# Rework of the first sequence's norm/transpose schedule into groups of four tiles, with retimed weight conversion pacing

A Trainium2 kernel in raw Bass for eight cores, reviewed for correctness before it was run.

## The reference

~~~python
import jax, jax.numpy as jnp
from jax import lax
import numpy as np
D_MODEL = 2048
BATCH = 16
SEQ = 2048
DEPTH = 1
HEAD_DIM = 128
ATTN_PATTERNS = ((128, 1), (512, 4), (2048, 16))
N_GROUPS = len(ATTN_PATTERNS)
HEADS_PER_GROUP = 4
ATTN_QKV = N_GROUPS * HEADS_PER_GROUP * HEAD_DIM
ATTN_OUT = HEADS_PER_GROUP * HEAD_DIM
BLK = 128
CONV_WIDTH = 1024
CONV_K = 3
MEM_LEN = 256
MEM_HEADS = 4
MEM_HEAD_DIM = 256
MEM_W = MEM_HEADS * MEM_HEAD_DIM
N_BRANCH = 3
EPS = 1e-6
SPLIT_SIZES = (ATTN_QKV, ATTN_QKV, ATTN_QKV, ATTN_OUT,
               CONV_WIDTH, CONV_WIDTH, CONV_WIDTH, CONV_WIDTH,
               MEM_W, MEM_W, N_BRANCH * D_MODEL)
IN_COLS = int(sum(SPLIT_SIZES))
SPLIT_IDX = [int(i) for i in np.cumsum(SPLIT_SIZES)[:-1]]
kernel_name = "hybrid_dilated_attn_shortconv_memory_gated_merge"
def rms_norm(t, g):
    tf = t.astype(jnp.float32)
    y = tf * lax.rsqrt(jnp.mean(tf * tf, axis=-1, keepdims=True) + EPS) * g.astype(jnp.float32)
    return y.astype(t.dtype)
def banded_causal_attn(q, k, v, span):
    N, L, H, E = q.shape
    nb = -(-L // BLK)
    pad = nb * BLK - L
    q = jnp.pad(q, ((0, 0), (0, pad), (0, 0), (0, 0)))
    k = jnp.pad(k, ((0, 0), (BLK, pad), (0, 0), (0, 0)))
    v = jnp.pad(v, ((0, 0), (BLK, pad), (0, 0), (0, 0)))
    qb = q.reshape(N, nb, BLK, H, E)
    def two_blocks(t):
        t = t.reshape(N, nb + 1, BLK, H, E)
        return jnp.concatenate([t[:, :-1], t[:, 1:]], axis=2)
    kb, vb = two_blocks(k), two_blocks(v)
    s = jnp.einsum('nbqhe,nbkhe->nbhqk', qb.astype(jnp.float32), kb.astype(jnp.float32)) * (E ** -0.5)
    qpos = jnp.arange(BLK)[:, None] + BLK
    kpos = jnp.arange(2 * BLK)[None, :]
    rel = qpos - kpos
    band = (rel >= 0) & (rel <= span)
    valid = (jnp.arange(nb)[:, None] * BLK + kpos - BLK) >= 0
    mask = band[None] & valid[:, None, :]
    s = jnp.where(mask[None, :, None], s, -jnp.inf)
    m = jnp.max(s, axis=-1, keepdims=True)
    p = jnp.exp(s - m)
    den = jnp.sum(p, axis=-1, keepdims=True)
    o = jnp.einsum('nbhqk,nbkhe->nbqhe', p / den, vb.astype(jnp.float32))
    lse = (m + jnp.log(den))[..., 0]
    o = o.reshape(N, nb * BLK, H, E)[:, :L]
    lse = lse.transpose(0, 1, 3, 2).reshape(N, nb * BLK, H)[:, :L]
    return o, lse
def dilated_causal_attn(q, k, v, window, dilation):
    B, S, H, E = q.shape
    L = S // dilation
    def to_classes(t):
        return t.reshape(B, L, dilation, H, E).transpose(0, 2, 1, 3, 4).reshape(B * dilation, L, H, E)
    o, lse = banded_causal_attn(to_classes(q), to_classes(k), to_classes(v), window // dilation)
    o = o.reshape(B, dilation, L, H, E).transpose(0, 2, 1, 3, 4).reshape(B, S, H, E)
    lse = lse.reshape(B, dilation, L, H).transpose(0, 2, 1, 3).reshape(B, S, H)
    return o, lse
def setup_inputs(seed: int = 0) -> dict:
    key = jax.random.key(seed)
    ks = jax.random.split(key, 16)
    f32 = jnp.float32
    def w(k, shape, fan_in):
        return jax.random.normal(k, shape, f32) * (fan_in ** -0.5)
    def gain(k, shape):
        return 1.0 + 0.02 * jax.random.normal(k, shape, f32)
    return {
        "x": jax.random.normal(ks[0], (BATCH, SEQ, D_MODEL), f32),
        "mem": jax.random.normal(ks[1], (BATCH, MEM_LEN, D_MODEL), f32),
        "norm_g": gain(ks[2], (D_MODEL,)),
        "mem_norm_g": gain(ks[3], (D_MODEL,)),
        "w_in": w(ks[4], (D_MODEL, IN_COLS), D_MODEL),
        "attn_q_norm": gain(ks[5], (N_GROUPS, HEAD_DIM)),
        "attn_k_norm": gain(ks[6], (N_GROUPS, HEAD_DIM)),
        "conv_w": w(ks[7], (CONV_K, CONV_WIDTH), CONV_K),
        "mem_w_kv": w(ks[8], (D_MODEL, 2 * MEM_W), D_MODEL),
        "mem_q_norm": gain(ks[9], (MEM_HEAD_DIM,)),
        "mem_k_norm": gain(ks[10], (MEM_HEAD_DIM,)),
        "w_br_attn": w(ks[11], (ATTN_OUT, D_MODEL), ATTN_OUT),
        "w_br_conv": w(ks[12], (CONV_WIDTH, D_MODEL), CONV_WIDTH),
        "w_br_mem": w(ks[13], (MEM_W, D_MODEL), MEM_W),
        "w_out": w(ks[14], (D_MODEL, D_MODEL), D_MODEL),
    }
def reference(x, mem, norm_g, mem_norm_g, w_in, attn_q_norm, attn_k_norm, conv_w,
              mem_w_kv, mem_q_norm, mem_k_norm, w_br_attn, w_br_conv, w_br_mem, w_out):
    B, S, D = x.shape
    for _layer in range(DEPTH):
        h = rms_norm(x, norm_g)
        proj = jnp.einsum('bsd,dc->bsc', h, w_in)
        (q, k, v, z_attn, conv_b, conv_c, conv_v, z_conv,
         mem_q, z_mem, gates) = jnp.split(proj, SPLIT_IDX, axis=-1)
        q = q.reshape(B, S, N_GROUPS, HEADS_PER_GROUP, HEAD_DIM)
        k = k.reshape(B, S, N_GROUPS, HEADS_PER_GROUP, HEAD_DIM)
        v = v.reshape(B, S, N_GROUPS, HEADS_PER_GROUP, HEAD_DIM)
        outs, lses = [], []
        for g, (window, dilation) in enumerate(ATTN_PATTERNS):
            qg = rms_norm(q[:, :, g], attn_q_norm[g])
            kg = rms_norm(k[:, :, g], attn_k_norm[g])
            o, lse = dilated_causal_attn(qg, kg, v[:, :, g], window, dilation)
            outs.append(o)
            lses.append(lse)
        alpha = jax.nn.softmax(jnp.stack(lses, axis=0), axis=0)
        a = jnp.sum(alpha[..., None] * jnp.stack(outs, axis=0), axis=0)
        a = a.reshape(B, S, ATTN_OUT).astype(x.dtype) * jax.nn.silu(z_attn)
        u = conv_c * conv_v
        y = sum(conv_w[j] * jnp.pad(u, ((0, 0), (j, 0), (0, 0)))[:, :S] for j in range(CONV_K))
        c = conv_b * y * jax.nn.silu(z_conv)
        mh = rms_norm(mem, mem_norm_g)
        mkv = jnp.einsum('bmd,dc->bmc', mh, mem_w_kv)
        mk, mv = jnp.split(mkv, 2, axis=-1)
        M = mem.shape[1]
        mq = rms_norm(mem_q.reshape(B, S, MEM_HEADS, MEM_HEAD_DIM), mem_q_norm)
        mk = rms_norm(mk.reshape(B, M, MEM_HEADS, MEM_HEAD_DIM), mem_k_norm)
        mv = mv.reshape(B, M, MEM_HEADS, MEM_HEAD_DIM)
        ms = jnp.einsum('bshe,bmhe->bhsm', mq.astype(jnp.float32), mk.astype(jnp.float32)) * (MEM_HEAD_DIM ** -0.5)
        mp = jax.nn.softmax(ms, axis=-1)
        mo = jnp.einsum('bhsm,bmhe->bshe', mp, mv.astype(jnp.float32))
        mo = mo.reshape(B, S, MEM_W).astype(x.dtype) * jax.nn.silu(z_mem)
        gt = jax.nn.sigmoid(gates.astype(jnp.float32).reshape(B, S, N_BRANCH, D)).astype(x.dtype)
        merged = (gt[:, :, 0] * jnp.einsum('bsc,cd->bsd', a, w_br_attn)
                  + gt[:, :, 1] * jnp.einsum('bsc,cd->bsd', c, w_br_conv)
                  + gt[:, :, 2] * jnp.einsum('bsc,cd->bsd', mo, w_br_mem))
        x = x + jnp.einsum('bsd,de->bse', merged, w_out)
    return x
~~~

## The kernel before

This version passed the check below.

Parts that the change does not touch are left out, as marked.

~~~python
import contextlib
import numpy as np
import ml_dtypes
import concourse.bass as bass
import concourse.mybir as mybir
from concourse.bass_utils import run_bass_kernel_spmd
F32 = mybir.dt.float32
BF16 = mybir.dt.bfloat16
AF = mybir.ActivationFunctionType
ALU = mybir.AluOpType
S = 2048
D = 2048
NKC = 16
INC = 17408
EPS = 1e-6
NW = 6
DEPTH = NW - 1
C_Q, C_K, C_V, C_ZA = 0, 1536, 3072, 4608
C_CB, C_CC, C_CV, C_CZ = 5120, 6144, 7168, 8192
C_MQ, C_MZ, C_G = 9216, 10240, 11264
DIL = (1, 4, 16)
class _Op:
# ... lines 23 to 35 left out
class Prog:
    ENGS = ("pe", "act", "dve", "pool", "sp")
# ... lines 38 to 40 left out
    def op(self, eng, fn, reads=(), writes=()):
# ... lines 42 to 44 left out
        o.eng, o.fn, o.reads, o.writes, o.is_dma = eng, fn, _parts(reads), _parts(writes), False
        o.token = None
        o.pre = None
        self.ops.append(o)
    def dma(self, eng, fn, chan, reads=(), writes=()):
# ... lines 50 to 55 left out
        R = len(chan.sems)
        o.token = (chan.sems[n % R], 16 * (n // R + 1))
        o.pre = (chan.sems[n % R], 16 * (n // R)) if n >= R else None
        self.ops.append(o)
    def analyze(self, eng_sems, epoch=4096):
# ... lines 61 to 108 left out
    def emit(self, eng_name, eng):
        waited = {}
        for o in self.ops:
            if o.eng != eng_name:
                continue
            toks = [self.ops[d].token for d in o.deps]
            if o.pre is not None:
                toks.append(o.pre)
            for sem, val in toks:
# ... lines 118 to 126 left out
def build(nseq=2, debug=False):
    nc = bass.Bass("TRN2", target_bir_lowering=False)
    def din(name, shape, dt=F32):
        return nc.dram_tensor(name, list(shape), dt, kind="ExternalInput").ap()
# ... lines 131 to 149 left out
    y = nc.dram_tensor("y", [nseq, S, D], F32, kind="ExternalOutput").ap()
    dbg = None
    if debug:
        dbg = nc.dram_tensor("dbg", [128, 36 * 2048], BF16, kind="ExternalOutput").ap()
    def dscr(name, nblk, nk):
        return nc.dram_tensor(name, [nblk, 128, nk, 128], BF16, kind="Internal").ap()
    ws = {
# ... lines 157 to 161 left out
        "out": nc.dram_tensor("ws_out", [16, 128, 4, 512], BF16, kind="Internal").ap(),
    }
    mts = nc.dram_tensor("mts", [4, 128, 16, 512], BF16, kind="Internal").ap()
# ... lines 165 to 174 left out
    with es:
        def sb(name, shape, dt):
            return es.enter_context(nc.sbuf_tensor(name, list(shape), dt))
        hT = sb("hT", [128, 16, 2048], BF16)
        bo = sb("bo", [128, 20, 2048], BF16)
        Db = sb("Db", [128, 4, 2048], BF16)
        wp = sb("wp", [128, NW, 2048], BF16)
        tmp = sb("tmp", [128, 7, 512], F32)
        ub = sb("ub", [128, 2, 514], F32)
# ... lines 184 to 189 left out
        gq = sb("gq", [128, 3], F32)
        gk = sb("gk", [128, 3], F32)
        gmq = sb("gmq", [128, 2], F32)
        gmk = sb("gmk", [128, 2], F32)
        cw = sb("cw", [128, 3, 8], F32)
        sml = sb("sml", [128, 16], F32)
        psb = [es.enter_context(nc.psum_tensor("ps%d" % i, [128, 512], F32)) for i in range(8)]
        def sem(name):
            return es.enter_context(nc.semaphore(name))
        eng_sems = {e: [sem("s_%s_%d" % (e, i)) for i in range(6)] for e in ("pe", "act", "dve", "pool")}
        eng_sems["sp"] = []
        ch_w = _Chan([sem("c_w%d" % i) for i in range(NW)])
        ch_cv = _Chan([sem("c_cv%d" % i) for i in range(8)])
        ch_x = _Chan([sem("c_x%d" % i) for i in range(4)])
        ch_st = _Chan([sem("c_st%d" % i) for i in range(4)])
        ch_n = _Chan([sem("c_n%d" % i) for i in range(4)])
        ch_m = _Chan([sem("c_m%d" % i) for i in range(4)])
        ch_c = _Chan([sem("c_c%d" % i) for i in range(4)])
        def emit_all(P, plan):
            ps_idle = list(range(8))
            def ps_alloc():
                assert ps_idle, "all psum banks live"
                return ps_idle.pop(0)
            def ps_free(i):
                assert i not in ps_idle
                ps_idle.append(i)
            def PSB(i):
                return ("ps", i)
            def T(i):
                return tmp[:, i, :]
            def TB(i):
                return tmp[:, i, :].bitcast(BF16)
            def TK(i):
                return ("tmp", i)
            def BO(j, c=None):
                return ("bo", j) if c is None else ("bo", j, c)
            def mm(out, lhsT, rhs, start, stop, reads, writes):
                P.op("pe", lambda e: e.matmul(out, lhsT, rhs, start=start, stop=stop, skip_group_check=True),
                     reads, writes)
            def act(out, in_, func, reads, writes, scale=None, bias=None, accum_out=None):
                kw = {}
                if scale is not None:
                    kw["scale"] = scale
                if bias is not None:
                    kw["bias"] = bias
                if accum_out is not None:
                    kw["accum_out"] = accum_out
                P.op("act", lambda e: e.activation(out=out, in_=in_, func=func, **kw), reads, writes)
            def tt(eng, out, in0, in1, op, reads, writes):
                P.op(eng, lambda e: e.tensor_tensor(out=out, in0=in0, in1=in1, op=op), reads, writes)
            def stt(out, in0, scalar, in1, op0, op1, reads, writes):
                P.op("dve", lambda e: e.scalar_tensor_tensor(out=out, in0=in0, scalar=scalar, in1=in1,
                                                             op0=op0, op1=op1), reads, writes)
            def ts(eng, out, in0, scalar1, op0, reads, writes):
                P.op(eng, lambda e: e.tensor_scalar(out=out, in0=in0, scalar1=scalar1, scalar2=None, op0=op0),
                     reads, writes)
            def cp(eng, out, in_, reads, writes):
                if eng == "act":
                    P.op("act", lambda e: e.activation(out=out, in_=in_, func=AF.Copy), reads, writes)
                else:
                    P.op(eng, lambda e: e.tensor_copy(out=out, in_=in_), reads, writes)
            wst = {"req": [], "issued": 0, "consumed": 0, "conv": 0, "cap": NW, "gate": []}
            CONV_AHEAD = 32
            def w_convert_upto(n):
                paced = wst["cap"] + 3 * max(0, wst["consumed"] - NW) // 2
                while wst["conv"] < min(len(plan), n, paced):
                    for (name, j) in plan[wst["conv"]]:
                        convert(name, j, wst["gate"])
                    wst["conv"] += 1
            def w_issue(n):
                desc = plan[n]
                slot = n % NW
                off = 0
                for (name, j) in desc:
                    nk = wnk[name]
                    dst = wp[:, slot, off * 128:(off + nk) * 128]
                    src = ws[name][j].rearrange("p k c -> p (k c)")
                    P.dma("sp", lambda e, dst=dst, src=src: e.dma_start(out=dst, in_=src), ch_w,
                          reads=[("ws", name, j)], writes=[("w", slot)])
                    off += nk
            def w_prefetch(limit):
                w_convert_upto(limit + CONV_AHEAD - NW)
                while wst["issued"] < min(len(plan), limit):
                    w_issue(wst["issued"])
                    wst["issued"] += 1
            def wget_group(descs, hold=0):
                descs = [tuple(d) for d in descs]
                if P.dry:
                    wst["req"].extend(descs)
                    return [(None, None)] * len(descs)
                n0 = wst["consumed"]
                assert len(descs) <= NW
                for i, d in enumerate(descs):
                    assert plan[n0 + i] == d, (n0 + i, plan[n0 + i], d)
                w_convert_upto(n0 + CONV_AHEAD)
                while wst["issued"] < min(len(plan), n0 + NW - hold):
                    w_issue(wst["issued"])
                    wst["issued"] += 1
                wst["consumed"] += len(descs)
                out = []
                for i in range(len(descs)):
                    slot = (n0 + i) % NW
                    out.append((wp[:, slot, :].rearrange("p (k c) -> p k c", c=128), ("w", slot)))
                return out
            def wget(*desc):
                return wget_group([desc])[0]
            conv_done = set()
            def convert(name, j, gate):
                if (name, j) in conv_done:
                    return
                conv_done.add((name, j))
                dst = ws[name][j]
                src = wsrc[name][j // 4, j % 4] if name == "out" else wsrc[name][j]
                P.dma("pool", lambda e: e.dma_start(out=dst, in_=src), ch_cv, reads=gate, writes=[("ws", name, j)])
            def cdma(dst, src, key):
                P.dma("sp", lambda e: e.dma_start(out=dst, in_=src, allow_slow_non_contiguous=True), ch_c, writes=[key])
            def constants():
                with nc.allow_non_contiguous_dma(reason="tiny const loads"):
                    cdma(gq[:], attn_q_norm.rearrange("g e -> e g"), "gq")
                    cdma(gk[:], attn_k_norm.rearrange("g e -> e g"), "gk")
                    cdma(m01[:], c_m01, "m01")
                    cdma(m2[:], c_m2, "m2")
                    cdma(m0[:], c_m0, "m0")
                    cdma(cw[:], conv_w.rearrange("j (c p) -> p j c", p=128), "cw")
                    cdma(gmq[:], mem_q_norm.rearrange("(e p) -> p e", p=128), "gmq")
                    cdma(gmk[:], mem_k_norm.rearrange("(e p) -> p e", p=128), "gmk")
            if not P.dry:
                cdma(ident[:], c_ident, "ident")
                P.op("dve", lambda e: e.memset(ones[:], 1.0), writes=["ones"])
            def norm_transpose(tiles, xslots, eng, first):
                nx = len(xslots)
                xs = [bo[:, k:k + 2, :].rearrange("p a b -> p (a b)").bitcast(F32) for k in xslots]
                xk = [[BO(k), BO(k + 1)] for k in xslots]
                if first:
                    gb, gbk = bo[:, 8:10, :].rearrange("p a b -> p (a b)").bitcast(F32), [BO(8), BO(9)]
                else:
                    gb, gbk = tmp[:, 0:4, :].rearrange("p a b -> p (a b)"), [TK(k) for k in range(4)]
                hb = [Db[:, 0, :], Db[:, 1, :]]
                hbk = [[("mT", k) for k in range(4)], [("mT", k) for k in range(4, 8)]]
                nt = len(tiles)
                chan = ch_n if eng == "pool" else ch_x
                def load(i):
                    src = tiles[i][0]
                    P.dma(eng, lambda e, s3=i % nx, src=src: e.dma_start(out=xs[s3], in_=src), chan, writes=xk[i % nx])
                def gain(i):
                    gvec = tiles[i][1]
                    if i == 0 or tiles[i - 1][1] is not gvec:
                        P.dma(eng, lambda e: e.dma_start(out=gb, in_=gvec.partition_broadcast(128)), chan, writes=gbk)
                def stats(i):
                    s3, s = i % nx, i % 2
                    ssq = sml[:, s:s + 1]
                    lnv = sml[:, 2 + s:3 + s]
                    rstd = sml[:, 4 + s:5 + s]
                    act(hb[s], xs[s3], AF.Square, xk[s3], hbk[s] + [("ssq", s)], accum_out=ssq)
                    act(lnv, ssq, AF.Ln, [("ssq", s)], [("lnv", s)], scale=1.0 / D, bias=EPS)
                    act(rstd, lnv, AF.Exp, [("lnv", s)], [("rstd", s)], scale=-0.5)
                def scaled(i):
                    s3, s = i % nx, i % 2
                    rstd = sml[:, 4 + s:5 + s]
                    stt(hb[s], xs[s3], rstd, gb, ALU.mult, ALU.mult, xk[s3] + gbk + [("rstd", s)], hbk[s])
                def turned(i):
                    s = i % 2
                    dstT, col, dst_keys = tiles[i][2:5]
                    for half in range(2):
                        b_ = ps_alloc()
                        pv = psb[b_][:].bitcast(BF16)
                        for q in range(8):
                            kc = half * 8 + q
                            o_ = pv[:, q * 128:(q + 1) * 128]
                            i_ = hb[s][:, kc * 128:(kc + 1) * 128]
                            P.op("pe", lambda e, o_=o_, i_=i_: e.transpose(o_, i_, ident[:]),
                                 hbk[s] + ["ident"], [PSB(b_)])
                        dst = dstT[:, half * 8:(half + 1) * 8, col:col + 128]
                        srcp = pv.rearrange("p (q t) -> p q t", t=128)
                        cp("act" if half == 0 else "dve", dst, srcp, [], [PSB(b_)] + dst_keys[half])
                        ps_free(b_)
                gain(0)
                for i in range(min(nx, nt)):
                    load(i)
                yield
                for i in range(nt + 1):
                    if i >= 1:
                        turned(i - 1)
                    if first:
                        yield
                    if i < nt:
                        if i:
                            gain(i)
                        stats(i)
                        scaled(i)
                        if i + nx < nt:
                            load(i + nx)
                    yield
            def HT(*cs):
                return [("hT", half, c) for half in range(2) for c in cs]
            def proj_fm(wv, wk, c):
                b_ = ps_alloc()
                for kc in range(NKC):
                    mm(psb[b_][:], wv[:, kc, :], hT[:, kc, c * 512:(c + 1) * 512], kc == 0, kc == NKC - 1,
                       [wk] + HT(c), [PSB(b_)])
                return b_
            def rms_a(banks, t_sq):
                sqv = TB(t_sq)
                for i, b_ in enumerate(banks):
                    act(sqv[:, i * 512:(i + 1) * 512], psb[b_][:], AF.Square, [], [PSB(b_), TK(t_sq)])
            def rms_b1(banks, t_sq):
                sqv = TB(t_sq)
                n = len(banks)
                sb_ = ps_alloc()
                for i in range(n):
                    mm(psb[sb_][:], ones[:], sqv[:, i * 512:(i + 1) * 512], i == 0, i == n - 1,
                       ["ones", TK(t_sq)], [PSB(sb_)])
                return sb_
            def rms_b2(banks, sb_, gains, outs, out_keys, ndim, t_r, view=None):
                view = view or (lambda a: a)
                act(T(t_r), psb[sb_][:], AF.Ln, [], [PSB(sb_), TK(t_r)], scale=1.0 / ndim, bias=EPS)
                ps_free(sb_)
                act(T(t_r), T(t_r), AF.Exp, [], [TK(t_r)], scale=-0.5)
                for i, b_ in enumerate(banks):
                    stt(outs[i], view(psb[b_][:]), gains[i], view(T(t_r)), ALU.mult, ALU.mult,
                        [TK(t_r)] + gains_keys, [PSB(b_)] + out_keys[i])
                    ps_free(b_)
            pend = []
            def flush_pending():
                todo = pend[:]
                del pend[:]
                for f in todo:
                    f()
            rr = {"n": 0}
            def qk_chunk(wv, wk, c, gain, dst, out_key):
                out, view = dst
                b_ = proj_fm(wv, wk, c)
                flush_pending()
                k = rr["n"] % 2
                rr["n"] += 1
                t_sq, t_r = (0, 1) if k == 0 else (5, 4)
                rms_a([b_], t_sq)
                def fin():
                    sb_ = rms_b1([b_], t_sq)
                    rms_b2([b_], sb_, [gain], [out], [out_key], 128, t_r, view)
                pend.append(fin)
            gains_keys = ["gq", "gk", "gmq", "gmk"]
            def silu_exp(zb, t):
                act(T(t), psb[zb][:], AF.Exp, [], [PSB(zb), TK(t)], scale=-1.0)
                act(T(t), T(t), AF.Ln, [], [TK(t)], bias=1.0)
                act(T(t), T(t), AF.Exp, [], [TK(t)], scale=-1.0)
            ykeys = []
            MK = [("mT", k) for k in range(4)]
            MV = [("mT", k) for k in range(4, 8)]
            def memrows(si):
                if si == 0:
                    return bo[:, 10:12, :].rearrange("p a b -> p (a b)").rearrange("p (k t) -> p k t", t=256), [BO(10), BO(11)]
                return (Db[:, 2:4, :].rearrange("p a b -> p (a b)").rearrange("p (k t) -> p k t", t=256),
                        [("mT", k) for k in range(8, 16)])
            def norms(si, xslots, eng):
                mhT, MH = memrows(si)
                tiles = [(x[si, i * 128:(i + 1) * 128, :], norm_g, hT, i * 128, [[("hT", 0, i // 4)], [("hT", 1, i // 4)]])
                         for i in range(16)]
                tiles += [(mem[si, i * 128:(i + 1) * 128, :], mem_norm_g, mhT, i * 128, [MH, MH]) for i in range(2)]
                return norm_transpose(tiles, xslots, eng, si == 0)
            for si in range(nseq):
# ... lines 451 to 503 left out
                def conv_block(j, wts):
                    (wZ, kZ), (wB, kB), (wC, kC), (wV, kV) = wts
                    for c in range(4):
# ... lines 507 to 513 left out
                        ps_free(bZ)
                        yield
                        bB = proj_fm(wB, kB, c)
                        tt("dve", T(3), psb[bB][:], T(3), ALU.mult, [], [PSB(bB), TK(3)])
                        ps_free(bB)
                        yield
                        bC = proj_fm(wC, kC, c)
                        cp("act", u[:, 2:514], psb[bC][:], [], [PSB(bC), uk])
                        ps_free(bC)
                        yield
                        bV = proj_fm(wV, kV, c)
                        tt("dve", u[:, 2:514], psb[bV][:], u[:, 2:514], ALU.mult, [], [PSB(bV), uk])
# ... lines 526 to 531 left out
                        tt("pool", bo[:, 4 + j, c * 512:(c + 1) * 512], T(2), T(3), ALU.mult, [TK(2), TK(3)],
                           [BO(4 + j)])
                        yield
                sqt, mqt = Db[:, 2, 0:1024], Db[:, 2, 1024:2048]
                pts = [Db[:, 3, 0:1024], Db[:, 3, 1024:2048]]
                MSQ, MMQ = [("mT", 8), ("mT", 9)], [("mT", 10), ("mT", 11)]
                MP = [[("mT", 12), ("mT", 13)], [("mT", 14), ("mT", 15)]]
# ... lines 539 to 571 left out
                    for e in range(2):
                        for mt in range(2):
                            mm(psb[mob[e]][:], mv[:, mt, mh * 256 + e * 128:mh * 256 + (e + 1) * 128],
                               pT[:, mt * 512:(mt + 1) * 512], mt == 0, mt == 1, MV + pk, [PSB(mob[e])])
                    act(T(1), psb[dnb][:], AF.Ln, [], [PSB(dnb), TK(1)])
                    ps_free(dnb)
                    u["mob"] = mob
                def mem_z(u):
                    u["zb"] = []
                    for e in range(2):
                        zb = proj_fm(u["wz"][e][0], u["wz"][e][1], u["c"])
                        u["zb"].append(zb)
                        act(T(2 + e), psb[zb][:], AF.Exp, [], [PSB(zb), TK(2 + e)], scale=-1.0)
                        act(T(2 + e), T(2 + e), AF.Ln, [], [TK(2 + e)], bias=1.0)
                def mem_gate(u):
                    mh, c = u["mh"], u["c"]
                    cs = slice(c * 512, (c + 1) * 512)
                    for e in range(2):
                        t = 2 + e
                        tt("dve", T(t), T(t), T(1), ALU.add, [TK(1)], [TK(t)])
                        act(T(t), T(t), AF.Exp, [], [TK(t)], scale=-1.0)
                    for e in range(2):
                        t, zb, mb = 2 + e, u["zb"][e], u["mob"][e]
                        tt("dve", T(t), psb[zb][:], T(t), ALU.mult, [], [PSB(zb), TK(t)])
                        ps_free(zb)
                        tt("dve", bo[:, 12 + mh * 2 + e, cs], psb[mb][:], T(t), ALU.mult, [TK(t)],
                           [PSB(mb), BO(12 + mh * 2 + e)])
                        ps_free(mb)
                def mem_wq(mh, hold):
                    return wget_group([[("in", (C_MQ + mh * 256 + e * 128) // 128)] for e in range(2)], hold=hold)
                MEMSTEPS = (((mem_keys, 0), (mem_keys, 1)), ((mem_keys, 2), (mem_keys, 3), (mem_vals, 0)),
                            ((mem_vals, 1),))
                def qk_dst(g, which, row, c):
                    if g == 0:
                        if which:
                            return row[:, c * 512:(c + 1) * 512], None
                        v = row[:, c * 512:(c + 1) * 512].rearrange("p (r i) -> p i r", r=4)
                        return v, lambda a: a.rearrange("p (i r) -> p i r", r=4)
                    d = DIL[g]
                    v = row.rearrange("p (r i) -> p i r", r=d)[:, c * 512 // d:(c + 1) * 512 // d, :]
                    return v, lambda a: a.rearrange("p (i r) -> p i r", r=d)
                for h in range(4):
                    if si == 0 and h:
                        for f_, k_ in MEMSTEPS[h - 1]:
                            f_(k_)
                    qT = [bo[:, 12 + g, :] for g in range(3)]
                    kT = [bo[:, 15 + g, :] for g in range(3)]
                    Vt = [v_.rearrange("p (j e) -> p j e", e=128) for v_ in (bo[:, 18, :], bo[:, 19, :], Db[:, 2, :])]
                    VK = [[BO(18)], [BO(19)], [("mT", k_) for k_ in range(8, 12)]]
                    szc = Db[:, 3, :]
                    ZK = [("mT", k_) for k_ in range(12, 16)]
                    if si == 0 and h == 0:
                        wqk = wget_group([[("in", (cb_ + g * 512) // 128)] for g in range(3) for cb_ in (C_Q, C_K)],
                                         hold=NW)
                        if not P.dry:
                            nrm = norms(0, (0, 2, 4, 6), "sp")
                            next(nrm)
                            constants()
                            for i in range(4):
                                next(nrm)
                                next(nrm)
                                w_prefetch(i + 1)
                            next(nrm)
                            for c in range(4):
                                wst["gate"] = [("hT", 1, c)]
                                wst["cap"] = NW + 1 + 3 * c
                                w_convert_upto(CONV_AHEAD)
                                for i, (wv, wk) in enumerate(wqk):
                                    g, which = i // 2, i % 2
                                    qk_chunk(wv, wk, c, (gq, gk)[which][:, g:g + 1],
                                             qk_dst(g, which, (qT, kT)[which][g], c),
                                             [BO((12, 15)[which] + g)])
                                    if c == 0:
                                        w_prefetch(min(NW, i + 5))
                                    if c == 3:
                                        w_prefetch(NW + i + 1)
                                    if 0 < i < 5:
                                        next(nrm, None)
                                    if i < 4:
                                        next(nrm, None)
                    for g in range(3):
                        for which, cbase, dst, gn, gkey in ((0, C_Q, qT[g], gq, "gq"), (1, C_K, kT[g], gk, "gk")):
                            if si == 0 and h == 0:
                                continue
                            wv, wk = wget(("in", (cbase + g * 512 + h * 128) // 128))
                            if P.dry:
                                continue
                            for c in range(4):
                                qk_chunk(wv, wk, c, gn[:, g:g + 1], qk_dst(g, which, dst, c),
                                         [BO((12 if which == 0 else 15) + g)])
                        wv, wk = wget(("in", (C_V + g * 512 + h * 128) // 128))
                        if P.dry:
                            continue
                        d = DIL[g]
                        nbg_ = 16 // d
                        for jg in range(4):
                            b_ = ps_alloc()
                            for jj in range(4):
                                j = jg * 4 + jj
                                r, blk = j // nbg_, j % nbg_
                                st = blk * 128 * d + r
                                for kc in range(NKC):
                                    mm(psb[b_][:, jj * 128:(jj + 1) * 128], hT[:, kc, st:st + 127 * d + 1:d],
                                       wv[:, kc, :], jj == 0 and kc == 0, jj == 3 and kc == NKC - 1,
                                       [wk] + HT(*((jg,) if d == 1 else (jj,) if d == 4 else range(4))), [PSB(b_)])
                            flush_pending()
                            cp("act" if jg % 2 == 0 else "dve", Vt[g][:, jg * 4:(jg + 1) * 4, :],
                               psb[b_][:].rearrange("p (j e) -> p j e", e=128), [], [PSB(b_)] + VK[g])
                            ps_free(b_)
                    wv, wk = wget(("in", (C_ZA + h * 128) // 128))
                    if P.dry:
                        convw(2 * h)
                        convw(2 * h + 1)
                        if h == 3:
                            mem_wq(0, 4)
                        continue
                    for c in range(4):
                        b_ = proj_fm(wv, wk, c)
                        flush_pending()
                        silu_exp(b_, 2 + c % 2)
                        tt("dve", szc[:, c * 512:(c + 1) * 512], psb[b_][:], T(2 + c % 2), ALU.mult, [TK(2 + c % 2)],
                           [PSB(b_)] + ZK)
                        ps_free(b_)
                    P2 = [TB(6)[:, 0:1024], pc[:]]
                    P2K = [TK(6), "pc"]
                    def as_blocks(v):
                        return v.rearrange("p (b r i) -> p b r i", r=4, i=32)
                    def fronts2():
                        out = []
                        for i in range(4):
                            sc = [(j * 128, 128, kT[2][:, r * 128:(r + 1) * 128], qT[2][:, r * 128:(r + 1) * 128])
                                  for j, r in enumerate(range(4 * i, 4 * i + 4))]
                            out.append((sc, P2[i // 2][:, (i % 2) * 512:(i % 2) * 512 + 512], P2K[i // 2], m2[:], "m2", 2))
                        return out
                    def by_class(b, r0, n):
                        return b[:, r0 * 128:(r0 + n) * 128]
                    def by_block(b, b0, n):
                        return b.rearrange("p (r b i) -> p b r i", r=4, b=4)[:, b0:b0 + n]
                    def back2(c):
                        vals, sums = [], []
# ... lines 712 to 719 left out
                    def job0(c, p_, pv_, key):
                        b0 = 4 * c + 2 * p_
                        K = lambda b: kT[0][:, b * 128:(b + 1) * 128]
                        Q = lambda b, n: by_block(qT[0][:, c * 512:(c + 1) * 512], b - 4 * c, n)
                        B = lambda b, n: lambda a: by_block(a, b, n)
# ... lines 725 to 757 left out
                    for f_ in fronts2():
                        fronts.append(f_)
                        backs.append(None)
                    for c in range(4):
                        for kind in range(4):
# ... lines 763 to 781 left out
                    def job_back(idx):
                        if backs[idx] is None:
                            return
                        c, parts, opens, closes = backs[idx]
# ... lines 786 to 788 left out
                        for pi, (vals, sums, g_) in enumerate(parts):
                            first, last = opens and pi == 0, closes and pi == len(parts) - 1
                            for i, (pos, va, rhs, key) in enumerate(vals):
                                mm(pos(psb[numb][:]), va, rhs, first and i == 0, last and i == len(vals) - 1,
                                   [key] + VK[g_], [PSB(numb)])
                            for i, (pos, rhs, key) in enumerate(sums):
                                mm(pos(psb[denb][:]), ones[:], rhs, first and i == 0, last and i == len(sums) - 1,
                                   [key, "ones"], [PSB(denb)])
                        if closes:
# ... lines 798 to 807 left out
                    NJ = len(fronts)
                    def attention():
                        for idx in range(NJ + 2):
                            if idx < NJ:
                                job_front(idx)
                            if idx >= 2:
                                job_back(idx - 2)
                            yield
                    steps = attention()
                    for j in (2 * h, 2 * h + 1):
# ... lines 818 to 820 left out
                        for n_, _ in enumerate(conv_block(j, wc)):
                            next(steps, None)
                            if j == 7 and n_ == 10:
                                prev = {"n": 0, "mh": 0, "c": 0, "wq": wqs}
# ... lines 825 to 856 left out
                if debug and si == 0 and not P.dry:
                    P.dma("sp", lambda e: e.dma_start(out=dbg[:, 0:16 * 2048], in_=hT[:].rearrange("p a b -> p (a b)")),
                          ch_st, reads=HT(0, 1, 2, 3), writes=["dbg0"])
                    P.dma("sp", lambda e: e.dma_start(out=dbg[:, 16 * 2048:36 * 2048],
# ... lines 861 to 871 left out
                for dc in range(16):
                    n0 = wst["consumed"]
                    wts = wget_group([[("in", (C_G + br * 2048 + dc * 128) // 128)] for br in range(3)]
                                     + [[("ba", dc), ("bc", dc)], [("bm", dc)]])
# ... lines 876 to 878 left out
                    for c in range(4):
                        cs = slice(c * 512, (c + 1) * 512)
                        gb_ = []
                        for br in range(3):
                            gb_.append(proj_fm(wts[br][0], wts[br][1], c))
                            if c == 3:
                                w_prefetch(n0 + br + 1 + NW)
                        while late:
                            late.pop(0)()
# ... lines 888 to 893 left out
                        if c == 3:
                            w_prefetch(n0 + 4 + NW)
                        for k in range(8):
                            mm(psb[ab[2]][:], wM[:, k, :], bo[:, 12 + k, cs], k == 0, k == 7, [kM, BO(12 + k, c)],
                               [PSB(ab[2])])
                        if c == 3:
                            w_prefetch(n0 + 5 + NW)
                        for br in range(3):
                            act(T(br), psb[gb_[br]][:], AF.Sigmoid, [], [PSB(gb_[br]), TK(br)])
# ... lines 903 to 925 left out
                EDGES = [(0, 1)] + [(t,) for t in range(2, 13)] + [(13, 14, 15)]
                for nbk in range(4):
                    n0 = wst["consumed"]
                    wo = wget_group([[("out", nbk * 4 + q)] for q in range(4)])
                    if P.dry:
                        continue
                    for seg in EDGES:
                        obs = [ps_alloc() for _ in seg]
                        for q in range(4):
# ... lines 935 to 940 left out
                            if seg[-1] == 15:
                                w_prefetch(n0 + q + 1 + NW)
                        for t, ob in zip(seg, obs):
                            n = nbk * 16 + t
# ... lines 945 to 954 left out
                            if n % 3 == 0 and n != 3:
                                next(nxt, None)
                for _ in nxt:
                    pass
            if not P.dry:
                P.op("sp", lambda e: e.nop(), reads=ykeys + ["dbg0", "dbg1"], writes=[])
            return wst["req"]
        plan = emit_all(Prog(dry=True), None)
        P = Prog(dry=False)
        emit_all(P, plan)
# ... lines 965 to 982 left out
def _consts():
    bf = ml_dtypes.bfloat16
    k = np.arange(128)[:, None]
    q = np.arange(128)[None, :]
    prev = (k >= q).astype(np.float32)
    cur = (k <= q).astype(np.float32)
# ... lines 989 to 998 left out
_WNAMES = ("norm_g", "mem_norm_g", "w_in", "attn_q_norm", "attn_k_norm", "conv_w", "mem_w_kv",
           "mem_q_norm", "mem_k_norm", "w_br_attn", "w_br_conv", "w_br_mem", "w_out")
def kernel(**inputs):
# ... lines 1002 to 1004 left out
    B = x.shape[0]
# ... lines 1006 to 1018 left out
~~~

## The change

The start-up of the first sequence is rescheduled so that each 512-column chunk of `hT` is built from one group of four row tiles, taking exactly eight generator steps. While the q/k projections consume chunk `c`, the next group is spread over the six projections as 1, 1, 2, 2, 1, 1 steps. The fp32-to-bf16 weight conversions are throttled harder at first through smaller `cap` values and a gate on `hT`, so that the first x loads, now led by `load(0)`, get the DMA engines. The later sequence keeps its old tile order through the shared `prepared` helper.

~~~diff
--- before.py
+++ after.py
@@ -247,9 +247,9 @@
                 if eng == "act":
                     P.op("act", lambda e: e.activation(out=out, in_=in_, func=AF.Copy), reads, writes)
                 else:
                     P.op(eng, lambda e: e.tensor_copy(out=out, in_=in_), reads, writes)
-            wst = {"req": [], "issued": 0, "consumed": 0, "conv": 0, "cap": NW, "gate": []}
+            wst = {"req": [], "issued": 0, "consumed": 0, "conv": 0, "cap": 3, "gate": []}
             CONV_AHEAD = 32
             def w_convert_upto(n):
                 paced = wst["cap"] + 3 * max(0, wst["consumed"] - NW) // 2
                 while wst["conv"] < min(len(plan), n, paced):
@@ -362,24 +362,36 @@
                         dst = dstT[:, half * 8:(half + 1) * 8, col:col + 128]
                         srcp = pv.rearrange("p (q t) -> p q t", t=128)
                         cp("act" if half == 0 else "dve", dst, srcp, [], [PSB(b_)] + dst_keys[half])
                         ps_free(b_)
+                def prepared(i):
+                    if i:
+                        gain(i)
+                    stats(i)
+                    scaled(i)
+                    if i + nx < nt:
+                        load(i + nx)
+                load(0)
                 gain(0)
-                for i in range(min(nx, nt)):
+                for i in range(1, min(nx, nt)):
                     load(i)
                 yield
+                if first:
+                    for i in range(0, nt, 4):
+                        n = min(4, nt - i)
+                        for k in range(n + 2):
+                            if k >= 2:
+                                turned(i + k - 2)
+                                yield
+                            if k < n:
+                                prepared(i + k)
+                                yield
+                    return
                 for i in range(nt + 1):
                     if i >= 1:
                         turned(i - 1)
-                    if first:
-                        yield
                     if i < nt:
-                        if i:
-                            gain(i)
-                        stats(i)
-                        scaled(i)
-                        if i + nx < nt:
-                            load(i + nx)
+                        prepared(i)
                     yield
             def HT(*cs):
                 return [("hT", half, c) for half in range(2) for c in cs]
             def proj_fm(wv, wk, c):
@@ -629,13 +641,14 @@
                             constants()
                             for i in range(4):
                                 next(nrm)
                                 next(nrm)
+                                wst["gate"] = [("hT", 1, 0)]
+                                wst["cap"] = 3 + i
                                 w_prefetch(i + 1)
-                            next(nrm)
                             for c in range(4):
                                 wst["gate"] = [("hT", 1, c)]
-                                wst["cap"] = NW + 1 + 3 * c
+                                wst["cap"] = NW + (0, 1, 3, 6)[c]
                                 w_convert_upto(CONV_AHEAD)
                                 for i, (wv, wk) in enumerate(wqk):
                                     g, which = i // 2, i % 2
                                     qk_chunk(wv, wk, c, (gq, gk)[which][:, g:g + 1],
@@ -644,11 +657,9 @@
                                     if c == 0:
                                         w_prefetch(min(NW, i + 5))
                                     if c == 3:
                                         w_prefetch(NW + i + 1)
-                                    if 0 < i < 5:
-                                        next(nrm, None)
-                                    if i < 4:
+                                    for _ in range((1, 1, 2, 2, 1, 1)[i]):
                                         next(nrm, None)
                     for g in range(3):
                         for which, cbase, dst, gn, gkey in ((0, C_Q, qT[g], gq, "gq"), (1, C_K, kT[g], gk, "gk")):
                             if si == 0 and h == 0:
~~~

## The check

The check is the build for the chip, then a run in the instruction-level simulator with its race detector on. The run must end, and the outputs must be finite and agree with the reference within bounds. The ways it can end:

A. it passes
B. a data race: two accesses to the same memory (SBUF, PSUM or DRAM) that nothing orders, a PSUM bank conflict among them
C. a semaphore race: a wait that different increments can meet, or an increment or clear that is not ordered with a wait and can change what the wait sees
D. deadlock or hang: instructions wait on each other for ever, whether the build finds the cycle, the simulator stops, or the run times out
E. NaN or inf turns up in an output or on the way
F. wrong values: finite, but they differ from the reference by more than the check allows
G. a read of memory that was never written or still holds another tile's data, or an access out of bounds
H. the build refuses the kernel: no space, an operand or instruction that the hardware rules do not allow, or a check of the builder such as low-precision accumulation
I. the chip stops the program with an error

## The review, before the run

**Weight conversion against weight issue (highest risk).** `w_issue(n)` reads `("ws", name, j)`. If it is recorded before `convert` writes that block, the dependency points the wrong way and unwritten DRAM is loaded. So `conv >= issued` must hold at every step, and the change lowers `cap`.
- `wget_group(..., hold=NW)`: consumed is 0, paced is 3, so conv=3. The issue limit is 0+6-6=0. Consumed becomes 6.
- Warm-up loop, `cap = 3 + i` with `w_prefetch(i + 1)`: conv is 3, 4, 5, 6 and issued is 1, 2, 3, 4.
- c=0: cap 6, limit `min(NW, i+5)` gives 5, then 6. Equal at 6. Each `qk_chunk` finds its slot already issued.
- c=1 and c=2: caps 7 and 9, with no issue.
- c=3: cap 12, limits 7 to 12. Equal at 12, with no slack.
- Afterwards, with consumed=6+k, conv may reach 12+(3k)//2 and issue reaches at most 12+k. For k=0 this is 12/12, for k=1 13/13, for k=2 15/14. It never falls behind. The gate section's `w_prefetch(n0 + 5 + NW)` equals consumed+6, the same bound. The look-ahead terms `n0 + CONV_AHEAD` and `limit + CONV_AHEAD - NW` are larger still.

Nothing can consume a weight before this first group, because no activations exist yet. The dry pass returns before any of this.

**Generator step counts.** The first `next` does the loads and gain. Group 0 is prepared 0, prepared 1, turned 0, prepared 2, turned 1, prepared 3, turned 2, turned 3: eight yields. The warm-up loop makes exactly eight calls, so dropping the extra `next(nrm)` is right. Each chunk then makes 1+1+2+2+1+1=8 calls, so group c+1 is complete before chunk c+1 reads `HT(c)`. The mem tiles 16 and 17 need four steps during c=3. The surplus calls use `next(nrm, None)`.

**Buffers.**
- `hb` has two slots, `i % 2`. prepared(2) follows turned(0), prepared(3) follows turned(1), and prepared(4) follows turned(3). Safe.
- `xs` has four slots. `load(i + nx)` comes after `scaled(i)`. Safe.
- `gb` is rewritten only at tile 16, after scaled(15), and `gbk` orders it.
- `sml` statistics are keyed by slot, and each is consumed in the same `prepared`.
- x uses bo 0–7, the gain 8–9, mem rows 10–11, q/k 12–17. They are disjoint. `hb` uses Db 0–1, apart from the `tmp` slots of `qk_chunk`.

**PSUM.** `turned` allocates and frees one bank at a time. A pending `qk_chunk` bank, a new projection bank and the sum bank make about three live out of eight. Projections still start with `kc == 0`, so the PSUM page's first-matmul clear of the written bits still holds whatever the bank rotation.

**Gate and deadlock.** Conversions now name `("hT", 1, 0)` while group 0 is still being written. Turned(1)'s DVE copy therefore waits for conversion 3, which waits for turned(0). This costs time, but every dependency points backward in recorded order and each engine emits in that order. No cycle forms across pool, DVE and SP.

**Semaphores.** Putting `load(0)` before `gain(0)` only permutes the `ch_x` ring, and in the later sequence the `ch_n` ring. `o.pre` still waits for the previous use of each semaphore, which meets the DMA page's rule of one semaphore per in-flight transfer. Values remain 16 per use.

**Later sequence.** With `first` false the loop is still turned(i-1), prepared(i), yield, with the same body and yield count.

**Numerics.** Same operations, operands and dtypes. Only the order moves.

**Least trust:** the `cap` value at c=3, `NW + 6`, which matches the issue limit of 12 exactly. It holds by the count above. The remaining doubt lies in the parts not shown, chiefly `analyze`.

A 93%, B 2%, C 1%, D 1%, E 1%, F 1%, G 1%, H 0%, I 0%.

Forecast: A.

## The result

The version passed the check. It also gave the right result on a Trainium2 chip.

## An earlier try

An earlier version of this change produced NaN or inf:

~~~text
NonfiniteError: ws_in has 262144 nan elements, 100%
~~~

From that version to this one:

~~~diff
--- before.py
+++ after.py
@@ -641,19 +641,19 @@
                             constants()
                             for i in range(4):
                                 next(nrm)
                                 next(nrm)
                                 wst["gate"] = [("hT", 1, 0)]
                                 wst["cap"] = 3 + i
                                 w_prefetch(i + 1)
                             for c in range(4):
                                 wst["gate"] = [("hT", 1, c)]
-                                wst["cap"] = NW + (0, 1, 3, 5)[c]
+                                wst["cap"] = NW + (0, 1, 3, 6)[c]
                                 w_convert_upto(CONV_AHEAD)
                                 for i, (wv, wk) in enumerate(wqk):
                                     g, which = i // 2, i % 2
                                     qk_chunk(wv, wk, c, (gq, gk)[which][:, g:g + 1],
                                              qk_dst(g, which, (qT, kT)[which][g], c),
                                              [BO((12, 15)[which] + g)])
                                     if c == 0:
                                         w_prefetch(min(NW, i + 5))
                                     if c == 3:
~~~

## Which parts matter

Each of these was run through the same check:

- the change without its part at lines 251 to 251 (from `wst = {"req": [], "issued": 0, "consumed": 0, "conv": 0, "cap": NW, "g`) of the kernel before: passed the check
- the change without its part at lines 373 to 381 (from `if first:`) of the kernel before: passed the check

## Why

The riskiest place is the ordering of each weight's conversion against its load. `w_issue` reads `("ws", name, j)` and `convert` writes it. The load is safe only if the conversion is recorded first, so while blocks are loaded for the first time `conv` must not be smaller than `issued`. The bound on `conv` is `wst["cap"] + 3 * max(0, wst["consumed"] - NW) // 2`.

In the first group, `consumed` is 6, so the second term is zero and `cap` alone sets the bound.
- The warm-up raises `cap` from 3 to 6 while `w_prefetch(i + 1)` issues 1 to 4.
- At c=0 the cap is 6 and the limit `min(NW, i + 5)` reaches 6.
- At c=1 and c=2 the caps are 7 and 9, and nothing is issued.
- At c=3 the cap is 12 and `w_prefetch(NW + i + 1)` reaches 12 at i=5. The numbers meet exactly.

No line shown changes the cap after that. After k further weights the bound is 12 + (3k)//2 against an issue limit of 12 + k. It is equal again at k=1, 13 to 13, and ahead from k=2.

The earlier try decides this point. Its only difference is 5 in place of the last 6, which makes the c=3 cap 11. At i=5 plan entry 11 is issued while only entries 0 to 10 have been converted. The load then fills a weight slot from scratch DRAM that nothing has written. The tool reported `ws_in has 262144 nan elements, 100%`, and one block of that scratch is 128·16·128 = 262144 elements. By the same count entry 12 would also have been issued one step early, at k=1, with the bound at 12 and the limit at 13. No run shows that second read.

The initial `"cap": 3` is not needed for correctness. With that part left out, the first `wget_group` converts six weights at once with an empty gate. That moves entries 3 to 5 earlier and drops their gate, and the version passed.

The generator's step count comes next. One group of four tiles yields eight times: prepared 0, prepared 1, turned 0, prepared 2, turned 1, prepared 3, turned 2, turned 3. The warm-up makes eight calls after the first `next(nrm)`, and `(1, 1, 2, 2, 1, 1)` also sums to eight. Hence all four tiles of a 512-column chunk are recorded before `proj_fm` reads `HT(c)`. A sum of seven would leave part of a later chunk's transposes recorded after some of the projections that read them (not run).

The two `hb` slots hold because `turned(i)` is always recorded before `prepared(i + 2)`. This is so inside a group, and a group drains fully before the next starts. Each `xs` slot is reloaded by `load(i + nx)` after `scaled(i)` has read it.

The later sequence still uses the loop at the bottom of `norm_transpose`. The run that left out the change at lines 373 to 381 kept the old inlined body there, and it passed. Since `first` returns before that loop, the old `if first: yield` was dead code in that run and the rest equals `prepared(i)`. The part is a refactoring.

The gate `("hT", 1, 0)` is used while that chunk is still being written. Conversion entry 3 reads it after `turned(0)` and before `turned(1)` in recorded order. The later copy may wait for the conversion, but every wait points back in that order, and no cycle arises.

The evidence does not settle whether the new order is faster. It also does not exercise the other values of the step tuple, the gate or the two intermediate caps separately.

## On a chip

The version also gave the right result on a Trainium2 chip, so what stays open is a slip like the earlier try's: the simulator marked the unwritten scratch block with NaN, and nothing shown says what such a block holds on a chip, where it might give finite wrong values. The ordering of conversion before load rests on the code's semaphores; the Trainium skill's "DMA: Bandwidth & Descriptors" says that only a wait on the first transfer's full completion count orders a dependent DMA.

## The review in hindsight

The forecast was right. The step that decided it was the count of conversions against issues, ending in "c=3: cap 12, limits 7 to 12. Equal at 12, with no slack." It took the bound from `paced` and the demand from `w_prefetch(NW + i + 1)` and compared them at the last trip.

The review then named that same cap, `NW + 6`, as the place of least trust. The earlier try failed at exactly that value when it was one smaller, and with the symptom the review's first paragraph describes: unwritten DRAM loaded as a weight. The count for later weights, "For k=0 this is 12/12, for k=1 13/13", also shows why equality at the group's end was enough.

Its claim that the later sequence has "the same body and yield count" follows from the code, and the run that left that part out passed as well. No real flaw shows, apart from a slip of index in the step count: chunk c+1 reads `HT(c + 1)`, not `HT(c)`.

## What to carry to other kernels

When a change lowers a pacing limit for a producer whose output a consumer prefetches, tabulate the producer's count and the consumer's limit at every trip, and follow the sum on past the section that sets the limit. Dependencies inferred from recorded order do not protect a read recorded before its write; here one unit less of pacing turned a passing kernel into one that read an unwritten block. Equal counts were enough here, where each step records its conversions before its loads; mark such a place, since it has no slack for the next retuning.
